# A change to a kernel

A Trainium2 kernel in raw Bass. Each change is traced through the code before it is run; then its result is given, and at the end why.

## The inputs

From the reference program:

~~~python
D_MODEL = 1024
BATCH = 1
SEQ = 512
DEPTH = 2
CHUNK = 64
Q_BLOCK = 128
PLE_DIM = 256
EPS = 1e-6
NEG_INF = -1e30
SGU_WIDTH = 512
SGU_GROUPS = 4
SGU_GROUP_DIM = SGU_WIDTH // SGU_GROUPS
SGU_BLOCK = 128
POOL_WINDOWS = (2, 4, 8, 16)
POOL_WIDTH = 512
POOL_GROUPS = len(POOL_WINDOWS)
POOL_GROUP_DIM = POOL_WIDTH // POOL_GROUPS
MLA_HEADS = 4
MLA_NOPE = 128
MLA_ROPE = 64
MLA_QK = MLA_NOPE + MLA_ROPE
MLA_V = 128
MLA_WIDTH = MLA_HEADS * MLA_V
MLA_Q_RANK = 256
MLA_KV_RANK = 128
ROPE_THETA = 10000.0
SB_HEADS = 4
SB_HEAD_DIM = 128
SB_WIDTH = SB_HEADS * SB_HEAD_DIM
N_BRANCH = 4
IN_SIZES = (SGU_WIDTH, SGU_WIDTH, SGU_WIDTH,
            POOL_WIDTH, POOL_WIDTH,
            MLA_Q_RANK, MLA_KV_RANK, MLA_ROPE, MLA_WIDTH,
            SB_WIDTH, SB_WIDTH, SB_WIDTH, SB_WIDTH,
            N_BRANCH * D_MODEL)
N_IN = sum(IN_SIZES)
kernel_name = 'hybrid_gated_parallel_streaming_block'
~~~

The reference program's inputs, by name, type and shape:

~~~text
x: float32 [1, 512, 1024]
p: float32 [2, 1, 512, 256]
positions: int32 [1, 512]
norm_g: float32 [2, 1024]
w_in: float32 [2, 1024, 9664]
ln_v_g: float32 [2, 512]
ln_v_b: float32 [2, 512]
sgu_w: float32 [2, 4, 128, 128]
sgu_b: float32 [2, 4, 128]
w_a_out: float32 [2, 512, 1024]
pool_w: float32 [2, 4, 128, 128]
pool_scale: float32 [2, 512]
w_b_out: float32 [2, 512, 1024]
cq_norm_g: float32 [2, 256]
w_uq: float32 [2, 256, 768]
ckv_norm_g: float32 [2, 128]
w_ukv: float32 [2, 128, 1024]
q_norm_g: float32 [2, 192]
k_norm_g: float32 [2, 192]
w_c_out: float32 [2, 512, 1024]
w_d_out: float32 [2, 512, 1024]
w_o: float32 [2, 1024, 1024]
w_ple: float32 [2, 256, 1024]
ple_norm_g: float32 [2, 1024]
w_ple_gate: float32 [2, 1024, 1024]
~~~

## The kernel

This version passes the check below. Parts that the changes do not touch are left out, as marked.

~~~python
from contextlib import ExitStack
import numpy as np
import concourse.bass as bass
from concourse import mybir
F32 = mybir.dt.float32
F32R = mybir.dt.float32r
BF16 = mybir.dt.bfloat16
I32 = mybir.dt.int32
ALU = mybir.AluOpType
ACT = mybir.ActivationFunctionType
AXIS_X = mybir.AxisListType.X
P = 128
D_MODEL, SEQ, DEPTH = 1024, 512, 2
KD = D_MODEL // P
TB = SEQ // P
# ... lines 16 to 18 left out
HALF = ROPE // 2
QK = P + ROPE
EPS = 1e-6
NEG = -1e30
# ... lines 23 to 26 left out
LAT = 448
PAIR = 2
# ... lines 29 to 34 left out
RING = 4
def chunk_order():
# ... lines 37 to 49 left out
        d, e = 2 * i, 2 * i + 1
        names += ([f"gc{d}", f"gc{e}"] if i else []) + [f"yc{i}", f"ga{d}", f"gd{d}", f"yad{d}", f"ga{e}", f"gd{e}", f"yad{e}"]
# ... lines 52 to 57 stand in the diff
    made, at = {}, 0
    for name, width in parts:
# ... lines 60 to 64 left out
CC, CONSTS = columns(("ident", P), ("ones", P), ("negtri", P), ("neg_i", P), ("mask_c", P), ("mask_d", P),
# ... lines 66 to 70 left out
ROW_AT = {3: 0, 2: 512, 0: 896, 1: 1024}
COL_AT = {0: 0, 1: 512, 3: 896, 2: 1024}
TRI = 1280
WINDOW_BANKS, MIX_BANKS, BZ_BANKS, K_BANK = (4, 5, 6, 0), (0, 2, 3, 4), (7, 1, 6, 5), (6, 4)
MERGE_BANKS = (4, 5, 6, 0, 1, 2, 3, 7)
PIECES = ((0, 512), (512, 1024), (1024, TRI))
GROUPS = ((3,), (2, 0), (1,))
# ... lines 78 to 80 left out
def after(n):
    assert n >= 0
    return n + 1
# ... lines 84 to 89 left out
def build(nc, x_in, p_in, pos_in, w_in, par_in, rows_in, const_in, out):
    ctx = ExitStack()
    with ctx:
        def sb(name, shape, dt=F32):
            return ctx.enter_context(nc.sbuf_tensor(name, shape, dt))
# ... lines 95 to 99 left out
        h_hi = sb("h_hi", [P, KD * SEQ], F32R)
        h_lo = sb("h_lo", [P, KD * SEQ], F32R)
        act_at = (nc.sbuf_base + 31) // 32 * 32
        sb("act", [P, 4 * WIDE])
# ... lines 104 to 112 stand in the diff
        edge_lo = sb("edge_lo", [P, G * PAD], F32R)
        cs_tok = sb("cs_tok", [P, TB, 2, HALF])
        gain_row = sb("gain_row", [P, 2, 2, HALF])
        q_cos = sb("q_cos", [P, TB, 2, HALF])
# ... lines 117 to 128 left out
        def plan(start, stop, *items):
            made, o = [], start * K
            for name, shape, dt in items:
                made.append(at(name, o, [P, *shape], dt))
                o += -(-int(np.prod(shape)) * 4 // 32) * 32
            assert o <= stop * K <= ARENA, (items, o)
            return made
        act_hi = at("act_hi", 0, [P, 2 * WIDE], F32R, act_at)
        act_lo = at("act_lo", 2 * WIDE * 4, [P, 2 * WIDE], F32R, act_at)
        pooled_t = at("pooled_t", 0, [P, WIDE], F32, act_at)
# ... lines 139 to 144 stand in the diff
        vn_hi, vn_lo, rows = plan(36, 58, ("vn_hi", [TB, SEQ], F32R), ("vn_lo", [TB, SEQ], F32R),
                                  ("rows", [3, SEQ], F32))
        lat_t, krs, r_b, n_t, xh = plan(
            58, 79, ("lat_t", [TB, 3 * P], F32), ("krs", [TB, 2, HALF], F32), ("r_b", [SEQ], F32),
# ... lines 149 to 157 left out
        c_st, e_pad, u_pad, edge = plan(
# ... lines 159 to 164 left out
        kn_hi, kn_lo, qn_hi, qn_lo, kr_hi, kr_lo, qr_hi, qr_lo = plan(
# ... lines 166 to 177 left out
        dq_hi, dq_lo, dk_hi, dk_lo, z_s, sp, s_hi, s_lo, sz_a, sz_d = plan(
# ... lines 179 to 183 left out
        (m_part,) = plan(72, 76, ("m_part", [2, SEQ], F32))
        (th,) = plan(77, 85, ("th", [4, SEQ], F32))
        (e,) = plan(0, 16, ("e", [KD, SEQ], F32))
        p_raw, p_hi = plan(16, 24, ("p_raw", [2, SEQ], F32), ("p_hi", [2, SEQ], F32R))
# ... lines 188 to 193 stand in the diff
        def banks(b, n, width):
            return ps[:, b * 512:(b + n) * 512].rearrange("p (b c) -> p b c", b=n)[:, :, 0:width]
        def sem(name):
            return ctx.enter_context(nc.semaphore(name))
        def sems(names):
            return [sem(n) for n in names.split()]
        x_loaded = [sem(f"x_loaded{d}") for d in range(KD)]
        pos_loaded, par_loaded, const_loaded, rows_loaded, p_loaded, out_stored = sems(
            "pos_loaded par_loaded const_loaded rows_loaded p_loaded out_stored")
        first_hi_made, first_lo_made, last_half = sems("first_hi_made first_lo_made last_half")
        raw_loaded = [sem(f"raw_loaded{s}") for s in range(RING)]
# ... lines 205 to 207 left out
        ones_made, consts_made, rope_args, rope_sines, cs_ready, cs_taken = sems(
            "ones_made consts_made rope_args rope_sines cs_ready cs_taken")
        hx_hi_made, hx_made, n_squared, n_summed, n_total, n_var, n_root, n_diag, rb_ready, rb_made = sems(
# ... lines 211 to 213 left out
        lat_squared, lat_var, lat_root, lat_scaled, lat_taken, lat_ready, lat_hi_made, lat_made = sems(
            "lat_squared lat_var lat_root lat_scaled lat_taken lat_ready lat_hi_made lat_made")
        ln_var, ln_root, ln_taken, ln_scaled, vn_hi_made, ln_made = sems(
            "ln_var ln_root ln_taken ln_scaled vn_hi_made ln_made")
        bx_hi_made, bx_made, v_ready, v_hi_made, v_made = sems("bx_hi_made bx_made v_ready v_hi_made v_made")
        w_ready, pool_hi_made, pool_made, p_ready, pooled, bz_tanh, b_made, b_hi_made, act_b_made = sems(
            "w_ready pool_hi_made pool_made p_ready pooled bz_tanh b_made b_hi_made act_b_made")
        mix_ready, mix_taken, krr_made = sems("mix_ready mix_taken krr_made")
        k_ready, k_squared, q_squared, q_taken, qk_var, qk_root, k_made, q_rotated = sems(
            "k_ready k_squared q_squared q_taken qk_var qk_root k_made q_rotated")
        t_ready, t_hi_made, t_made = sems("t_ready t_hi_made t_made")
        s_ready, s_max, exp_made, p_made, pt_ready, pt_hi_made, pt_made, oc_ready, oc_gated, oc_hi_made, act_c_made = sems(
# ... lines 226 to 238 stand in the diff
            c = l * PARAMS + PC[name].start + i
            return par[:, c:c + 1]
        def sm(name, i=None, n=1):
            s = SM[name]
            return small[:, s] if i is None else small[:, s.start + i:s.start + i + n]
        def by_head(t, block):
            return t.rearrange("p (h t c) -> p h t c", h=G, t=TB)[:, :, block, :]
        def tile(t, i, n=SEQ):
            return t[:, i * n:(i + 1) * n]
        def number(l, name):
            return l * CHUNKS + AT[name]
        def end_of(l, name):
            c = number(l, name)
            return slot_done[c % RING], c // RING + 1
# ... lines 253 to 258 left out
        def gathered(l, name):
            kind, i = name.rstrip("0123456789"), name.lstrip("abcdefghijklmnopqrstuvwxyz")
            i = int(i) if i else 0
            to = w_raw_t[number(l, name) % RING]
            flat = to[:].rearrange("p k c -> p (k c)")
            by_rows = to[:].rearrange("p (k s) c -> p k s c", k=2)
            w = w_in[l * SOURCES:(l + 1) * SOURCES]
            whole = {"bz": lambda: S_BZ[i], "cz": lambda: S_CZ[i], "gb": lambda: S_M1 + 3 * i,
                     "gc": lambda: S_M1 + 3 * i + 1, "ga": lambda: S_M2 + 3 * i, "gd": lambda: S_M2 + 3 * i + 1,
                     "yad": lambda: S_M2 + 3 * i + 2, "dq": lambda: S_H2 + 6 * i, "dk": lambda: S_H2 + 6 * i + 1,
                     "au": lambda: S_H2 + 6 * i + 3, "az": lambda: S_H2 + 6 * i + 4, "dz": lambda: S_H2 + 6 * i + 5,
                     "wo": lambda: S_WO + i, "ple": lambda: S_PLE + i, "gate": lambda: S_GATE + i}
            if kind in whole:
                return [(to[:], w[whole[kind]()])]
            if kind == "mix":
                return [(to[:, 0:G, :], w[S_MIX, :, 0:G, :])]
            if kind in ("yb", "yc"):
                first = G if kind == "yc" else 0
                return [(to[:, G * u:G * u + G, :], w[S_M1 + 3 * (2 * i + u) + 2, :, first:first + G, :])
                        for u in range(2)]
            if kind == "vp":
                return [(to[:, 0:G, :], w[S_V, :, 0:G, :])] + [
                    (to[:, G + g, :], w[S_HEAD + 4 * g, :, 5, :]) for g in range(G)]
            if kind == "kq":
                parts = []
                for h in range(PAIR):
                    s = S_HEAD + 4 * (PAIR * i + h)
                    for k in range(2):
                        o = k * PAIR * QK + h * QK
                        parts.append((flat[:, o:o + P], w[s, :, k, :]))
                        parts.append((flat[:, o + P:o + QK], w[s, :, 2 + k, 0:ROPE]))
                    o = 2 * PAIR * QK + h * P
                    parts.append((flat[:, o:o + P], w[s, :, 4, :]))
                return parts
            rows_of = slice(2 * i, 2 * i + 2)
            sources = {"lat": range(S_LAT, S_LAT + 4), "av": (S_AV, S_AV + 1, S_AV + 2, S_AV3), "bx": S_BX,
                       "dv": range(S_H2 + 2, S_H2 + 2 + 6 * G, 6)}[kind]
            return [(by_rows[:, :, s, :], w[c, :, rows_of, :]) for s, c in enumerate(sources)]
# ... lines 297 to 305 left out
        def _(sync):
            def load(l, name):
                c = number(l, name)
                if c >= RING:
                    sync.wait_ge(slot_done[c % RING], c // RING)
                for to, part in gathered(l, name):
                    sync.dma_start(to, part).then_inc(raw_loaded[c % RING], 16)
            def load_x(d):
                sync.dma_start(tile(x, d), x_in[:, d * SEQ:(d + 1) * SEQ]).then_inc(x_loaded[d], 16)
# ... lines 315 to 339 stand in the diff
                sync.dma_start(out[:, d * SEQ:(d + 1) * SEQ], tile(x, d)).then_inc(out_stored, 16)
# ... lines 341 to 347 left out
        def _(pool):
# ... lines 349 to 374 left out
        def _(pe):
# ... lines 376 to 379 left out
            def mm3(o, a_hi, a_lo, b_hi, b_lo, first=True, last=True, skip=False):
                pe.matmul(o, a_hi, b_hi, start=first, stop=False, skip_group_check=skip)
                pe.matmul(o, a_hi, b_lo, start=False, stop=False, skip_group_check=skip)
                return pe.matmul(o, a_lo, b_hi, start=False, stop=last, skip_group_check=skip)
# ... lines 384 to 424 left out
            def rope_rows(l):
                pe.wait_ge(gain_diag, after(l))
                pe.matmul(bank(2, P), ones[:], gain_d[:], start=True, stop=True).then_inc(gain_ready, 1)
                if l == 0:
                    pe.wait_ge(rope_sines, after(0))
                    for t in range(TB):
                        last = pe.transpose(ps[:, 512 + t * P:512 + (t + 1) * P], tile(cs_t, t, P), ident[:])
# ... lines 432 to 438 stand in the diff
                o = b * 512
                ch = slice(g * P, (g + 1) * P)
                pe.matmul(ps[:, o + PAD:o + BAND], bx_hi[:, 0, ch], m[:, PAD:BAND], start=True, stop=False,
                          skip_group_check=True)
                pe.matmul(ps[:, o + PAD:o + BAND], bx_lo[:, 0, ch], m[:, PAD:BAND], start=False, stop=False,
                          skip_group_check=True)
                mm3(ps[:, o:o + PAD], bx_hi[:, 0, ch], bx_lo[:, 0, ch], tile(edge_hi, g, PAD), tile(edge_lo, g, PAD),
                    False, False, True)
                for t in range(1, TB):
# ... lines 448 to 450 left out
                    last = pe.matmul(q, bx_lo[:, t, ch], m[:, 0:n], start=False, stop=t == TB - 1,
                                     skip_group_check=True)
# ... lines 453 to 458 left out
            def front(l):
                hx_hi, hx_lo = act_hi, act_lo
                for i in range(4):
                    if i == 3 and l:
                        norm_sums(l)
                    project_rows(l, f"lat{i}", i, hx_hi, hx_lo, 0, LAT, norm_sums if i == 3 and l == 0 else None)
                pe.wait_ge(n_var, after(l))
                project_rows(l, "av0", 0, hx_hi, hx_lo, 4)
# ... lines 467 to 473 stand in the diff
                pe.wait_ge(rb_made, after(l))
# ... lines 475 to 532 left out
            def scores(n):
                for h in range(PAIR):
                    for b in (3, 2, 0, 1):
                        s = 3 * h * 512 + ROW_AT[b]
                        keys = (b + 1) * P
                        mm3(ps[:, s:s + keys], qn_hi[:, h, b * P:keys], qn_lo[:, h, b * P:keys], kn_hi[:, h, 0:keys],
                            kn_lo[:, h, 0:keys], b != 0, False, True)
                for b in (3, 2, 0, 1):
                    keys = (b + 1) * P
                    for q, k in ((qr_hi, kr_hi), (qr_hi, kr_lo), (qr_lo, kr_hi)):
# ... lines 543 to 557 stand in the diff
                for kb in (0, 1, 3, 2):
                    for qb in range(kb, TB):
                        o = sc + COL_AT[kb] + (qb - kb) * P
# ... lines 561 to 563 left out
            def attend(n, head, b):
                pe.wait_ge(pt_made, after(n))
                at_ = (G + head) * SEQ
# ... lines 567 to 638 left out
            def stick_scores(n):
                pe.wait_ge(dq_made, after(n))
# ... lines 641 to 653 stand in the diff
                    for qb in range(kb, TB):
                        o = COL_AT[kb] + (qb - kb) * P
                        i = ROW_AT[qb] + kb * P
                        last = pe.transpose(ps[:, o:o + P], sp[:, i:i + P], ident[:])
                last.then_inc(at_ready, 1)
            def stick_attend(n, head):
                pe.wait_ge(a_split, after(n))
                if head:
                    pe.wait_ge(act_d_made, after(n - 1))
# ... lines 663 to 675 left out
            def heads_d(l):
                n0 = l * G
# ... lines 678 to 739 left out
            def tail(l):
                n0 = l * KD
# ... lines 742 to 758 left out
                pe.wait_ge(p_split, after(l))
                for d in range(KD):
                    if d % 4 == 0:
                        w_hi, w_lo = chunk(l, f"ple{d // 4}")
                    if d >= 2:
                        pe.wait_ge(e_taken, after(n0 + d - 2))
                    b = 4 + d % 2
                    mm3(bank(b), w_hi[:, d % 4 * 2, :], w_lo[:, d % 4 * 2, :], p_hi[:, 0, :], p_lo[:, 0, :], True,
                        False)
# ... lines 768 to 775 stand in the diff
                        pe.wait_ge(e_taken, after(n0 + 6 + d))
                    elif d == 2:
                        pe.wait_ge(o_root, after(l))
                    elif d >= 4:
                        pe.wait_ge(gate_scaled, after(n0 + d - 4))
# ... lines 781 to 799 left out
        def _(act):
            made = [0]
            def weights_up_to(l, name, ahead=0):
                stop = min(number(l, name) + ahead + 1, DEPTH * CHUNKS)
                for c in range(made[0], stop):
                    s, n = c % RING, width(ORDER[c % CHUNKS])
                    act.wait_ge(raw_loaded[s], loaded_at[c])
                    act.activation(w_hi_t[s][:, 0:n, :], w_raw_t[s][:, 0:n, :], ACT.Copy).then_inc(w_hi_made, 1)
                made[0] = max(made[0], stop)
            def gained(l, d):
                act.activation(tile(act_hi, d), tile(x, d), ACT.Copy, scale=col(l, "norm", d)).then_inc(hx_hi_made, 1)
                if l or d > 1:
# ... lines 812 to 820 stand in the diff
                if d:
                    gained(0, d)
                else:
                    act.activation(tile(act_hi, 0), tile(x, 0), ACT.Copy, scale=col(0, "norm", 0)).then_inc(hx_hi_made, 1)
                    act.wait_ge(raw_loaded[0], loaded_at[0])
                    act.activation(w_hi_t[0][:, 0:4, :], w_raw_t[0][:, 0:4, :], ACT.Copy).then_inc(first_hi_made, 1)
                    act.activation(w_hi_t[0][:, 4:8, :], w_raw_t[0][:, 4:8, :], ACT.Copy).then_inc(w_hi_made, 1)
                    made[0] = 1
                    act.activation(n_sq[:, 0, :], tile(x, 0), ACT.Square).then_inc(n_squared, 1)
                if d in (2, 4, 6):
                    weights_up_to(0, f"lat{d // 2}")
            def front(l):
                act.wait_ge(*end_of(l, "lat0"))
                weights_up_to(l, "lat3")
                act.wait_ge(*end_of(l, "lat1"))
                weights_up_to(l, "av0")
# ... lines 837 to 841 left out
                for t in range(TB):
                    act.activation(lat_sq[:, t, 0:2 * P], bank(t, 2 * P), ACT.Square, accum_out=sm("lat_sum", t))
                    last = act.activation(lat_sq[:, t, 2 * P:3 * P], ps[:, t * 512 + 2 * P:t * 512 + 3 * P], ACT.Square,
                                          accum_out=sm("lat_sum", TB + t))
                last.then_inc(lat_squared, 1)
                weights_up_to(l, "av2")
                act.wait_ge(lat_var, after(l))
                act.activation(sm("lat_root"), sm("lat_sum"), ACT.Sqrt).then_inc(lat_root, 1)
                if l == 0:
                    act.wait_ge(rope_args, after(0))
                    act.activation(cs_t[:], turns[:], ACT.Sin).then_inc(act_step, 1)
                    act.wait_ge(act_step, 1)
                    act.activation(cs_t[HALF:ROPE, :], ang[HALF:ROPE, :], ACT.Sin).then_inc(rope_sines, 1)
                    act.wait_ge(rope_sines, after(0))
                act.wait_ge(*end_of(l, "av0"))
                weights_up_to(l, "av3")
                act.wait_ge(*end_of(l, "av1"))
                weights_up_to(l, "bx0")
                act.wait_ge(rb_ready, after(l))
                act.activation(r_b[:], bank(0), ACT.Copy).then_inc(rb_made, 1)
                for k in range(KD):
                    act.wait_ge(h_scaled, after(l * KD + k))
                    act.activation(tile(h_hi, k), n_t[:, k % 2, :], ACT.Copy).then_inc(h_hi_made, 1)
                    if k == 3:
                        act.wait_ge(*end_of(l, "av2"))
                        weights_up_to(l, "bx1")
                act.wait_ge(*end_of(l, "av3"))
# ... lines 869 to 871 left out
                act.wait_ge(*end_of(l, "bx0"))
                weights_up_to(l, "bx3")
                def norm_high(t):
                    act.wait_ge(ln_scaled, after(l * TB + t))
                    act.activation(vn_hi[:, t, :], xh[:, t, :], ACT.Copy).then_inc(vn_hi_made, 1)
# ... lines 877 to 932 left out
            def exponentials(n, h):
                sc = 3 * h * 512
# ... lines 935 to 942 left out
            def keys_high(n, h):
                act.wait_ge(pt_ready, after(n))
                sc = 3 * h * 512
# ... lines 946 to 1007 left out
            def heads_d(l):
                for i in range(4):
                    act.wait_ge(*end_of(l, f"dv{i}"))
                    if i == 3:
                        for t in range(TB):
                            act.activation(by_head(d_hi[:], t), bank(t).rearrange("p (h c) -> p h c", h=G),
                                           ACT.Copy).then_inc(dv_hi_made, 1)
# ... lines 1015 to 1018 left out
                act.wait_ge(*end_of(l, "au0"))
# ... lines 1020 to 1028 stand in the diff
                        act.wait_ge(act_step, k)
                        act.activation(z_s[:, a:b], z_s[:, a:b], ACT.Exp, scale=-1.0).then_inc(act_step, 1)
                        exps.append(own.next())
                    for (a, b), k in zip(PIECES, exps):
                        act.wait_ge(act_step, k)
                        act.activation(z_s[:, a:b], z_s[:, a:b], ACT.Ln, bias=1.0).then_inc(z_log, 1)
# ... lines 1035 to 1083 left out
            def tail(l):
                n0 = l * KD
# ... lines 1086 to 1114 left out
            own = Steps(act_step)
# ... lines 1116 to 1124 left out
        def _(dve):
            step = Steps(dve_step)
            def settle(op):
                op.then_inc(dve_step, 1)
                dve.wait_ge(dve_step, step.next())
            def low(o, src, hi_part):
                return dve.tensor_tensor(o, src, hi_part.bitcast(F32), ALU.subtract)
            def gained_low(o, src, gain, hi_part):
                return dve.scalar_tensor_tensor(o, src, gain, hi_part.bitcast(F32), ALU.mult, ALU.subtract)
            def gained(l, d):
                n = l * KD + d
                dve.wait_ge(hx_hi_made, after(n))
                gained_low(tile(act_lo, d), tile(x, d), col(l, "norm", d), tile(act_hi, d)).then_inc(hx_made, 1)
                dve.wait_ge(n_squared, after(n))
                if d == 0:
                    dve.tensor_copy(n_acc[:], n_sq[:, 0, :]).then_inc(n_summed, 1)
                else:
                    dve.wait_ge(n_summed, after(n - 1))
                    dve.tensor_tensor(n_acc[:], n_acc[:], n_sq[:, d % 2, :], ALU.add).then_inc(n_summed, 1)
# ... lines 1144 to 1152 stand in the diff
                settle(dve.memset(u_pad[:], 0.0))
                settle(dve.tensor_copy(e_pad[:, 0:P], ident[:]))
                settle(dve.tensor_tensor_scan(u_pad[:, PAD:], ones[:, 0:1].to_broadcast([P, BAND]), e_pad[:], 0.0,
# ... lines 1156 to 1177 left out
            def rope_rest():
                for part in TWO_PI:
                    settle(dve.scalar_tensor_tensor(ang[:], turns[:], -part, ang[:], ALU.mult, ALU.add))
            def rope_arguments():
                settle(dve.tensor_scalar(ang[:], ang[:], PI_IN, -PI_IN, ALU.min, ALU.max))
                settle(dve.tensor_scalar(turns[:], ang[:], -1.0, None, ALU.mult))
                settle(dve.tensor_tensor(turns[:], turns[:], ang[:], ALU.max))
                dve.tensor_scalar(turns[:], turns[:], -1.0, float(np.pi / 2), ALU.mult, ALU.add).then_inc(rope_args, 1)
# ... lines 1186 to 1191 stand in the diff
            dve.wait_ge(first_hi_made, after(0))
            low(w_lo_t[0][:, 0:4, :], w_raw_t[0][:, 0:4, :], w_hi_t[0][:, 0:4, :]).then_inc(first_lo_made, 1)
            dve.wait_ge(n_squared, after(0))
            dve.tensor_copy(n_acc[:], n_sq[:, 0, :]).then_inc(n_summed, 1)
            for d in range(1, KD):
                gained(0, d)
                if d % 2 == 0:
                    i = d // 2
# ... lines 1200 to 1206 stand in the diff
                    gain_diag, 1)
                dve.tensor_scalar(sm("pool_gain"), par[:, l * PARAMS + PC["pool"].start:l * PARAMS + PC["pool"].stop],
                                  0.5, None, ALU.mult)
            def over(t, shape, axis):
                return t.unsqueeze(axis).broadcast_to(shape)
            def front(l):
                dve.wait_ge(n_total, after(l))
                dve.tensor_scalar(sm("v"), ps[:, 7 * 512:7 * 512 + TB], 1.0 / D_MODEL, EPS, ALU.mult, ALU.add).then_inc(
                    n_var, 1)
                dve.wait_ge(n_var, after(l))
                dve.tensor_scalar(sm("eps_v"), sm("v"), EPS, None, ALU.mult)
# ... lines 1218 to 1229 stand in the diff
                dve.scalar_tensor_tensor(sm("lat_sum", TB, TB), sm("lat_sum", TB, TB), 1.0 / P, sm("eps_v"), ALU.mult,
                                         ALU.add).then_inc(lat_var, 1)
                dve.wait_ge(lat_root, after(l))
                settle(dve.reciprocal(sm("lat_inv"), sm("lat_root")))
                lat = banks(0, TB, LAT)
# ... lines 1235 to 1238 left out
                dve.tensor_tensor(krs[:].rearrange("p t a c -> p t (a c)"), lat[:, :, 3 * P:LAT],
                                  over(sm("r"), [P, TB, ROPE], 2), ALU.mult).then_inc(lat_taken, 1)
                dve.wait_ge(lat_taken, after(l))
                flat = krs[:].rearrange("p t a c -> p (t a c)")
                settle(dve.tensor_tensor(n_t[:, 0, 0:TB * ROPE], flat, flat, ALU.mult))
                settle(dve.tensor_reduce(sm("kr_sum"), n_t[:, 0, 0:TB * ROPE].rearrange("p (t c) -> p t c", t=TB),
                                         AXIS_X, ALU.add))
                dve.wait_ge(rb_made, after(l))
                for k in range(KD + 1):
                    if k < KD:
                        if k > 1:
                            dve.wait_ge(h_made, after(l * KD + k - 2))
                        dve.scalar_tensor_tensor(n_t[:, k % 2, :], tile(x, k), col(l, "norm", k), r_b[:], ALU.mult,
                                                 ALU.mult).then_inc(h_scaled, 1)
                    if k:
                        dve.wait_ge(h_hi_made, after(l * KD + k - 1))
                        low(tile(h_lo, k - 1), n_t[:, (k - 1) % 2, :], tile(h_hi, k - 1)).then_inc(h_made, 1)
# ... lines 1256 to 1300 left out
                def rope_tables():
# ... lines 1302 to 1304 left out
                    full, part = [P, TB, 2, HALF], [P, TB, HALF]
# ... lines 1306 to 1347 left out
                for g, b in enumerate(MIX_BANKS):
# ... lines 1349 to 1352 left out
                    dve.tensor_tensor(mix_t[:, g, :].rearrange("p (t s) -> p t s", t=TB),
                                      bank(b).rearrange("p (t s) -> p t s", t=TB),
                                      over(rows[:, 2, g * P:(g + 1) * P], [P, TB, P], 1), ALU.add).then_inc(mix_taken, 1)
# ... lines 1356 to 1358 left out
            def branch_b(l, d, b):
# ... lines 1360 to 1364 left out
                dve.scalar_tensor_tensor(merged[:, d, :], th_b[:, d % 2, :], 1.0, bank(b), ALU.add, ALU.mult).then_inc(
                    yb_taken, 1)
# ... lines 1367 to 1373 stand in the diff
                        last = dve.tensor_tensor(sm("bias", h * TB + b), sm("top", h * TB + b),
                                                 sm("neg_rq", b * PAIR + h), ALU.mult)
# ... lines 1376 to 1384 left out
            def keys_low(n, h):
                sc = 3 * h * 512
# ... lines 1387 to 1455 left out
            def query_d(l, head):
                dve.wait_ge(*end_of(l, f"dq{head}"))
                settle(dve.tensor_scalar(dq_hi[:], bank(4), Q_SCALE_D, None, ALU.mult))
                gained_low(dq_lo[:], bank(4), Q_SCALE_D, dq_hi[:]).then_inc(dq_made, 1)
            def key_d(n):
                dve.wait_ge(dk_hi_made, after(n))
                low(dk_lo[:], bank(5), dk_hi[:]).then_inc(dk_made, 1)
            def heads_d(l):
                for t in range(TB):
                    dve.wait_ge(dv_hi_made, after(l * TB + t))
                    low(by_head(d_lo[:], t), bank(t).rearrange("p (h c) -> p h c", h=G), by_head(d_hi[:], t)).then_inc(
                        dv_made, 1)
                query_d(l, 0)
# ... lines 1469 to 1474 stand in the diff
                        for q in GROUPS[k]:
                            back = slice(ROW_AT[q] + (q + 1) * P - 1, ROW_AT[q] - 1 if ROW_AT[q] else None, -1)
                            last = dve.tensor_tensor_scan(past[:, back], ones[:, 0:1].to_broadcast([P, (q + 1) * P]),
                                                          sp[:, back], 0.0, ALU.mult, ALU.add)
                        settle(last)
                        dve.tensor_tensor(sp[:, a:b], ps[:, a:b], past[:, a:b], ALU.subtract).then_inc(past_made, 1)
                    dve.wait_ge(az_tanh, after(n))
                    dve.scalar_tensor_tensor(sz_a[:], sz_a[:], 1.0, bank(7), ALU.add, ALU.mult).then_inc(az_taken, 1)
# ... lines 1483 to 1502 left out
            def merge(l):
# ... lines 1504 to 1509 left out
                for i in range(KD // 2):
                    at_ = [MERGE_BANKS[(12 * i + u) % 8] for u in range(12)]
# ... lines 1512 to 1529 left out
            def tail(l):
                n0 = l * KD
                for d in range(KD):
                    dve.wait_ge(*end_of(l, f"wo{d}"))
                    dve.tensor_tensor(tile(x, d), tile(x, d), bank(d % 4), ALU.add).then_inc(x_moved, 1)
                    dve.wait_ge(x_moved, after(n0 + d))
                    settle(dve.tensor_scalar(tile(h_hi, d), tile(x, d), col(l, "ple", d), None, ALU.mult))
                    gained_low(tile(h_lo, d), tile(x, d), col(l, "ple", d), tile(h_hi, d)).then_inc(ple_hx_made, 1)
                    dve.wait_ge(o_squared, after(n0 + d))
                    if d == 0:
                        dve.tensor_copy(o_acc[:], o_sq[:, 0, :]).then_inc(o_summed, 1)
                    else:
                        dve.wait_ge(o_summed, after(n0 + d - 1))
                        dve.tensor_tensor(o_acc[:], o_acc[:], o_sq[:, d % 2, :], ALU.add).then_inc(o_summed, 1)
                    if d == 1:
# ... lines 1545 to 1550 stand in the diff
                if l + 1 < DEPTH:
                    gain_rows(l + 1)
                def weighed(d):
                    t = o_t[:, d % 2, :]
                    dve.wait_ge(gate_tanh, after(n0 + d))
                    dve.wait_ge(e_taken, after(n0 + KD - 1))
                    settle(dve.scalar_tensor_tensor(t, t, 1.0, e[:, d, :], ALU.add, ALU.mult))
                    dve.scalar_tensor_tensor(tile(x, d), t, 0.5, tile(x, d), ALU.mult, ALU.add).then_inc(x_made, 1)
                def last_tile(d):
                    for u, b in enumerate((7, 3)):
                        c = slice(u * SEQ // 2, (u + 1) * SEQ // 2)
                        t, to, from_e = o_t[:, d % 2, c], tile(x, d)[:, c], e[:, d, c]
# ... lines 1563 to 1595 left out
def blocks(w):
# ... lines 1597 to 1601 left out
def weight_chunks(w, l):
    w_in = w["w_in"][l]
    def part(start, i=0, n=P):
# ... lines 1605 to 1632 left out
def constants():
# ... lines 1634 to 1638 left out
    parts = dict(
        ident=(row == col), ones=np.ones((P, P)), negtri=-1.0 * (row >= col), neg_i=NEG * (row == col),
        mask_c=(col // 64 > row // 64), mask_d=(row >= col),
        keep=(row < P // 2),
# ... lines 1643 to 1674 left out
~~~

## The check

Each version is built for the chip and then run in the instruction-level simulator with its race detector on. The run must end, and the outputs must be finite and agree with the reference within bounds. A version can fail by a data race, a semaphore race, a deadlock, NaN or inf, wrong values, a read of memory that it has not written, or a refusal by the build. The simulator fills memory that was never written with NaN and refuses most reads of bytes that still belong to an earlier tile.

## Change 1, to the kernel above

~~~diff
--- before.py
+++ after.py
@@ -52,6 +52,7 @@
     names += [f"wo{d}" for d in range(KD)] + ["ple0", "ple1"] + [f"gate{d}" for d in range(KD)]
     return names
 ORDER = chunk_order()
+ROWS_BY = "av3"
 AT = {name: j for j, name in enumerate(ORDER)}
 CHUNKS = len(ORDER)
 def columns(*parts):
@@ -104,9 +105,8 @@
         w_hi_t = [sb(f"w_hi{s}", [P, 8, P], F32R) for s in range(RING)]
         ident = sb("ident", [P, P])
         ones = sb("ones", [P, P])
-        neg_i = sb("neg_i", [P, P], BF16)
-        mask_c = sb("mask_c", [P, P], BF16)
-        mask_d = sb("mask_d", [P, P], BF16)
+        ones_r = sb("ones_r", [P, P], F32R)
+        mask_d = sb("mask_d", [P, P])
         keep = sb("keep", [P, 1])
         window = sb("window", [P, G * BAND], F32R)
         edge_hi = sb("edge_hi", [P, G * PAD], F32R)
@@ -139,6 +139,7 @@
         sz_b = at("sz_b", 2 * WIDE * 4, [P, WIDE], F32, act_at)
         bx_hi, bx_lo = plan(0, 16, ("bx_hi", [TB, SEQ], F32R), ("bx_lo", [TB, SEQ], F32R))
         n_sq, n_acc, n_r = plan(24, 32, ("n_sq", [2, SEQ], F32), ("n_acc", [SEQ], F32), ("n_r", [SEQ], F32))
+        n_hi, n_lo = plan(24, 28, ("n_hi", [SEQ], F32R), ("n_lo", [SEQ], F32R))
         cqn_hi, cqn_lo, ckvn_hi, ckvn_lo = plan(
             24, 36, ("cqn_hi", [2, SEQ], F32R), ("cqn_lo", [2, SEQ], F32R), ("ckvn_hi", [SEQ], F32R),
             ("ckvn_lo", [SEQ], F32R))
@@ -188,6 +189,7 @@
         (p_lo,) = plan(32, 36, ("p_lo", [2, SEQ], F32R))
         o_acc, o_sq, o_r, o_t = plan(72, 84, ("o_acc", [SEQ], F32), ("o_sq", [2, SEQ], F32), ("o_r", [SEQ], F32),
                                      ("o_t", [2, SEQ], F32))
+        o_hi, o_lo = plan(80, 84, ("o_hi", [SEQ], F32R), ("o_lo", [SEQ], F32R))
         ps = ctx.enter_context(nc.psum_tensor("ps", [P, 8 * 512], F32))
         def bank(b, n=512):
             return ps[:, b * 512:b * 512 + n]
@@ -226,13 +228,13 @@
             "s_ready s_max exp_made p_made pt_ready pt_hi_made pt_made oc_ready oc_gated oc_hi_made act_c_made")
         gb_tanh, yb_ready, yb_taken, cz_tanh, cz_taken = sems("gb_tanh yb_ready yb_taken cz_tanh cz_taken")
         dv_hi_made, dv_made, dq_made, dk_hi_made, dk_made = sems("dv_hi_made dv_made dq_made dk_hi_made dk_made")
-        z_ready, z_log, past_made, a_exp, at_ready, a_made, a_split, od_ready, od_gated, od_hi_made, act_d_made = sems(
-            "z_ready z_log past_made a_exp at_ready a_made a_split od_ready od_gated od_hi_made act_d_made")
+        z_ready, z_masked, z_log, past_made, a_exp, at_ready, a_made, a_split, od_ready, od_gated, od_hi_made, act_d_made = sems(
+            "z_ready z_masked z_log past_made a_exp at_ready a_made a_split od_ready od_gated od_hi_made act_d_made")
         az_tanh, az_taken, a_gated, a_hi_made, act_a_made, dz_tanh, dz_taken = sems(
             "az_tanh az_taken a_gated a_hi_made act_a_made dz_tanh dz_taken")
         g_tanh, y_ready, y_taken, m_done = sems("g_tanh y_ready y_taken m_done")
-        x_moved, ple_hx_made, o_squared, o_summed, o_total, o_root, o_inv, p_split = sems(
-            "x_moved ple_hx_made o_squared o_summed o_total o_root o_inv p_split")
+        x_moved, ple_hx_made, o_squared, o_summed, o_split, o_total, o_root, o_inv, p_split = sems(
+            "x_moved ple_hx_made o_squared o_summed o_split o_total o_root o_inv p_split")
         e_ready, e_taken, gate_scaled, gate_tanh, x_made = sems("e_ready e_taken gate_scaled gate_tanh x_made")
         block = ctx.enter_context(nc.Block())
         def col(l, name, i=0):
@@ -315,25 +317,28 @@
             load_x(0)
             sync.wait_ge(par_loaded, 16)
             load_x(1)
-            for d in range(2, 4):
-                load_x(d)
+            load(0, "lat1")
+            sync.wait_ge(raw_loaded[1], 32)
+            load_x(2)
+            load_x(3)
             for i in range(2, 4):
                 load(0, f"lat{i}")
                 load_x(2 * i)
                 load_x(2 * i + 1)
+            load(0, "av0")
             sync.dma_start(freq[:], const_in[:, CC["inv_win"].start:CONSTS]).then_inc(pos_loaded, 16)
             sync.dma_start(pos_i[:], pos_in.partition_broadcast(P)).then_inc(pos_loaded, 16)
             sync.dma_start(c_st[:], const_in).then_inc(const_loaded, 16)
             for l in range(DEPTH):
                 for name in ORDER:
-                    if name == "av0":
+                    if name == ROWS_BY:
                         if l:
                             sync.wait_ge(*end_of(l - 1, "wo7"))
                         sync.dma_start(rows[:], rows_in[l].partition_broadcast(P)).then_inc(rows_loaded, 16)
                     if name == "wo0":
                         sync.wait_ge(act_a_made, after(l * G + G - 1))
                         sync.dma_start(p_raw[:], p_in[l]).then_inc(p_loaded, 16)
-                    if l or not name.startswith("lat"):
+                    if l or not (name.startswith("lat") or name == "av0"):
                         load(l, name)
             for d in range(KD - 1):
                 sync.wait_ge(x_made, after((DEPTH - 1) * KD + d))
@@ -432,7 +437,7 @@
                     last.then_inc(cs_ready, 1)
             def wake():
                 pe.wait_ge(ones_made, after(0))
-                for _ in range(15):
+                for _ in range(18):
                     pe.matmul(ps[:, 7 * 512:7 * 512 + P], ones[:], ones[:], start=True, stop=True)
             def windows(l, g, b):
                 m = tile(window, g, BAND)
@@ -467,7 +472,8 @@
                 project_rows(l, "av1", 1, hx_hi, hx_lo, 4)
                 pe.wait_ge(n_diag, after(l))
                 pe.wait_ge(lat_taken, after(l))
-                pe.matmul(bank(0), ones[:], n_r[:], start=True, stop=True).then_inc(rb_ready, 1)
+                pe.matmul(bank(0), ones_r[:], n_hi[:], start=True, stop=False)
+                pe.matmul(bank(0), ones_r[:], n_lo[:], start=False, stop=True).then_inc(rb_ready, 1)
                 project_rows(l, "av2", 2, hx_hi, hx_lo, 4)
                 rope_rows(l)
                 project_rows(l, "av3", 3, hx_hi, hx_lo, 4)
@@ -543,15 +549,10 @@
                         for h in range(PAIR):
                             s = 3 * h * 512 + ROW_AT[b]
                             at_ = slice(h * ROPE, (h + 1) * ROPE)
-                            pe.matmul(ps[:, s:s + keys], q[at_, b * P:keys], k[at_, 0:keys], start=False, stop=False,
-                                      skip_group_check=True)
-                for h in range(PAIR):
-                    for b in (3, 2, 0, 1):
-                        s = 3 * h * 512 + ROW_AT[b] + b * P
-                        last = pe.matmul(ps[:, s:s + P], neg_i[:], mask_c[:], start=False, stop=True,
-                                         skip_group_check=True)
-                        if b != 2:
-                            last.then_inc(s_ready, 1)
+                            last = pe.matmul(ps[:, s:s + keys], q[at_, b * P:keys], k[at_, 0:keys], start=False,
+                                             stop=q is qr_lo, skip_group_check=True)
+                            if q is qr_lo and b != 2:
+                                last.then_inc(s_ready, 1)
             def to_keys(n, h):
                 sc = 3 * h * 512
                 pe.wait_ge(p_made, after(n))
@@ -641,13 +642,10 @@
                 pe.wait_ge(dk_made, after(n))
                 for b in (3, 2, 0, 1):
                     s, keys = ROW_AT[b], (b + 1) * P
-                    mm3(ps[:, s:s + keys], tile(dq_hi, b, P), tile(dq_lo, b, P), dk_hi[:, 0:keys], dk_lo[:, 0:keys],
-                        b != 0, False, True)
-                for b in (3, 2, 0, 1):
-                    c = ROW_AT[b] + b * P
-                    last = pe.matmul(ps[:, c:c + P], mask_d[:], neg_i[:], start=False, stop=True,
-                                     skip_group_check=True)
-                last.then_inc(z_ready, 1)
+                    last = mm3(ps[:, s:s + keys], tile(dq_hi, b, P), tile(dq_lo, b, P), dk_hi[:, 0:keys],
+                               dk_lo[:, 0:keys], b != 0, True, True)
+                    if b != 2:
+                        last.then_inc(z_ready, 1)
             def stick_keys(n):
                 pe.wait_ge(a_exp, after(n * 3 + 2))
                 for kb in (0, 1, 3, 2):
@@ -768,8 +766,9 @@
                     last = mm3(bank(b), w_hi[:, d % 4 * 2 + 1, :], w_lo[:, d % 4 * 2 + 1, :], p_hi[:, 1, :],
                                p_lo[:, 1, :], False, True)
                     last.then_inc(done(l, f"ple{d // 4}") if d % 4 == 3 else e_ready, 1)
-                pe.wait_ge(o_summed, after(n0 + KD - 1))
-                pe.matmul(bank(6), ones[:], o_acc[:], start=True, stop=True).then_inc(o_total, 1)
+                pe.wait_ge(o_split, after(l))
+                pe.matmul(bank(6), ones_r[:], o_hi[:], start=True, stop=False)
+                pe.matmul(bank(6), ones_r[:], o_lo[:], start=False, stop=True).then_inc(o_total, 1)
                 pe.wait_ge(ple_hx_made, after(n0 + KD - 1))
                 for d in range(KD):
                     if d < 2:
@@ -812,9 +811,8 @@
                     act.wait_ge(n_summed, after(l * KD + d - 2))
                 act.activation(n_sq[:, d % 2, :], tile(x, d), ACT.Square).then_inc(n_squared, 1)
             act.dma_start(par[:], par_in).then_inc(par_loaded, 16)
-            for i in range(2):
-                for to, part in gathered(0, f"lat{i}"):
-                    act.dma_start(to, part).then_inc(raw_loaded[i], 16)
+            for to, part in gathered(0, "lat0"):
+                act.dma_start(to, part).then_inc(raw_loaded[0], 16)
             act.wait_ge(par_loaded, 16)
             for d in range(KD):
                 act.wait_ge(x_loaded[d], 16)
@@ -1020,9 +1018,9 @@
                 weights_up_to(l, "au0", 3)
                 for head in range(G):
                     n = l * G + head
-                    act.wait_ge(z_ready, after(n))
                     magnitudes, exps = [], []
-                    for a, b in PIECES:
+                    for k, (a, b) in enumerate(PIECES):
+                        act.wait_ge(z_masked, after(n * 3 + k))
                         act.activation(z_s[:, a:b], ps[:, a:b], ACT.Abs).then_inc(act_step, 1)
                         magnitudes.append(own.next())
                     for (a, b), k in zip(PIECES, magnitudes):
@@ -1144,9 +1142,9 @@
             def constants_taken():
                 dve.wait_ge(const_loaded, 16)
                 dve.tensor_copy(ident[:], c_st[:, CC["ident"]])
-                for t, name in ((neg_i, "neg_i"), (mask_c, "mask_c"), (mask_d, "mask_d"), (keep, "keep")):
-                    last = dve.tensor_copy(t[:], c_st[:, CC[name]])
-                last.then_inc(consts_made, 1)
+                dve.tensor_copy(keep[:], c_st[:, CC["keep"]])
+                settle(dve.tensor_tensor(mask_d[:], c_st[:, CC["mask_d"]], c_st[:, CC["ident"]], ALU.subtract))
+                dve.tensor_scalar(mask_d[:], mask_d[:], -1.0, -NEG, ALU.add, ALU.mult).then_inc(consts_made, 1)
                 dve.wait_ge(consts_made, after(0))
             def window_tables():
                 dve.memset(e_pad[:], 0.0)
@@ -1186,6 +1184,7 @@
             dve.memset(eps[:], EPS)
             dve.memset(ones[:], 1.0).then_inc(ones_made, 1)
             dve.wait_ge(ones_made, after(0))
+            dve.tensor_copy(ones_r[:], ones[:])
             dve.wait_ge(par_loaded, 16)
             dve.wait_ge(hx_hi_made, after(0))
             gained_low(tile(act_lo, 0), tile(x, 0), col(0, "norm", 0), tile(act_hi, 0)).then_inc(hx_made, 1)
@@ -1200,7 +1199,6 @@
                     dve.wait_ge(w_hi_made, after(i))
                     low(w_lo_t[i][:], w_raw_t[i][:], w_hi_t[i][:]).then_inc(first_lo_made, 1)
             rope_turns()
-            rope_rest()
             def gain_rows(l):
                 dve.tensor_scalar(gain_d[:, 0:ROPE], ident[:, 0:ROPE], col(l, "qr"), None, ALU.mult)
                 dve.tensor_scalar(gain_d[:, ROPE:P], ident[:, 0:ROPE], col(l, "kr"), None, ALU.mult).then_inc(
@@ -1218,12 +1216,14 @@
                 if l == 0:
                     constants_taken()
                     gain_rows(0)
+                    rope_rest()
+                    rope_arguments()
                 dve.wait_ge(n_root, after(l))
                 settle(dve.reciprocal(sm("r"), sm("root")))
-                dve.tensor_tensor(n_r[:].rearrange("p (t s) -> p t s", t=TB), over(ident[:], [P, TB, P], 1),
-                                  over(sm("r"), [P, TB, P], 2), ALU.mult).then_inc(n_diag, 1)
-                if l == 0:
-                    rope_arguments()
+                settle(dve.tensor_tensor(n_r[:].rearrange("p (t s) -> p t s", t=TB), over(ident[:], [P, TB, P], 1),
+                                         over(sm("r"), [P, TB, P], 2), ALU.mult))
+                settle(dve.tensor_copy(n_hi[:], n_r[:]))
+                low(n_lo[:], n_r[:], n_hi[:]).then_inc(n_diag, 1)
                 dve.wait_ge(lat_squared, after(l))
                 dve.scalar_tensor_tensor(sm("lat_sum", 0, TB), sm("lat_sum", 0, TB), 1.0 / (2 * P), sm("eps_v"),
                                          ALU.mult, ALU.add)
@@ -1367,7 +1367,11 @@
             def maxima(n, h):
                 sc = 3 * h * 512
                 for k, blocks in enumerate(GROUPS):
-                    dve.wait_ge(s_ready, after(n * 3 + k))
+                    dve.wait_ge(s_ready, after((n - h) * 3 + 2 * k + h))
+                    for b in blocks:
+                        o = sc + ROW_AT[b] + b * P + P // 2
+                        last = dve.memset(ps[0:P // 2, o:o + P // 2], NEG)
+                    settle(last)
                     for b in blocks:
                         s = sc + ROW_AT[b]
                         settle(dve.tensor_reduce(sm("top", h * TB + b), ps[:, s:s + (b + 1) * P], AXIS_X, ALU.max))
@@ -1469,6 +1473,13 @@
                 key_d(l * G)
                 for head in range(G):
                     n = l * G + head
+                    for k, blocks in enumerate(GROUPS):
+                        dve.wait_ge(z_ready, after(n * 3 + k))
+                        for b in blocks:
+                            own = ps[:, ROW_AT[b] + b * P:ROW_AT[b] + (b + 1) * P]
+                            last = dve.tensor_tensor(own, own, mask_d[:], ALU.add)
+                        last.then_inc(z_masked, 1)
+                    dve.wait_ge(z_masked, after(n * 3 + 2))
                     for k, (a, b) in enumerate(PIECES):
                         dve.wait_ge(z_log, after(n * 3 + k))
                         settle(dve.scalar_tensor_tensor(sp[:, a:b], ps[:, a:b], 0.0, z_s[:, a:b], ALU.max, ALU.add))
@@ -1545,6 +1556,9 @@
                         dve.wait_ge(p_loaded, (l + 1) * 16)
                         settle(dve.tensor_copy(p_hi[:], p_raw[:]))
                         low(p_lo[:], p_raw[:], p_hi[:]).then_inc(p_split, 1)
+                dve.wait_ge(o_summed, after(n0 + KD - 1))
+                settle(dve.tensor_copy(o_hi[:], o_acc[:]))
+                low(o_lo[:], o_acc[:], o_hi[:]).then_inc(o_split, 1)
                 dve.wait_ge(o_root, after(l))
                 dve.reciprocal(o_r[:], o_r[:]).then_inc(o_inv, 1)
                 dve.wait_ge(o_inv, after(l))
~~~

### Trace

1. Hunks in order.
- `ROWS_BY = "av3"` is added.
- `neg_i` and `mask_c` go, `mask_d` becomes fp32, `ones_r` [P,P] F32R is added (about +256 bytes per partition).
- `n_hi/n_lo` are placed at 24–28 K and `o_hi/o_lo` at 80–84 K.
- Semaphores `z_masked` and `o_split` are added.
- Sync queue: `lat1` moves here with a wait on `raw_loaded[1]`; `av0` is loaded early; `rows` is loaded before `av3`.
- PE: 18 wake matmuls; split `n` and `o` sums in banks 0 and 6; mask matmuls removed, with `s_ready` and `z_ready` on other matmuls.
- ACT: only `lat0` is loaded here; `z_masked` is waited per piece.
- DVE: the `mask_d` arithmetic, `ones_r`, rope calls moved, splits, a PSUM memset in `maxima`, mask adds in `heads_d`.

2. `n_hi/n_lo`. `n_sq` is [2,512] fp32 = 4096 bytes at 24 K, so `n_hi` covers its first half and `n_lo` its second; `n_r` is at 30–32 K and disjoint. Could an `n_sq` read be pending? The writes come after `dve.wait_ge(n_total, after(l))`, hence after the sum of squares. `cqn_hi` also lies at 24 K. ACT passes `act.wait_ge(rb_ready, after(l))`, an increment on the second matmul, but the writer of `cqn_hi` is in left-out lines. `n_r`, inside `cqn_lo`, already needed the same PE-read ordering. PE reads after `n_diag`, now on the `n_lo` write. No fault shown.

3. `o_hi/o_lo` lie exactly on `o_t` (80–84 K). Is `o_t` live? PE reads the split and raises `o_total`; then come `o_root`, `o_inv` and the gates, which fill `o_t` from that root. The earlier tenant `th` (77–85 K) belongs to the merge. `o_split` rises once per layer, and the wait is `after(l)`: 1, then 2. DVE's prior wait, `o_summed` at `n0 + KD - 1`, is on its own adds, so no loop forms. The F32R operands are both F32R and the ones are exact, so hi + lo keeps the precision.

4. `ones_r`. It is written by `dve.tensor_copy(ones_r[:], ones[:])` behind the `ones_made` wait. PE first reads it after `n_diag`, a later DVE instruction on a queue the Trainium skill calls strict FIFO, with many settled waits in between. Written before read.

5. Space: +256 bytes. The total cannot be formed because `ARENA` is in left-out lines.

6. `mask_d` values. The constant is (row ≥ col); minus the identity it is (row > col). Then (x − 1)·1e30 gives 0 for row > col and −1e30 for row ≤ col. The old product `mask_d.T @ neg_i` gave NEG where column ≥ row. Identical. The subtract is settled before the in-place scale, and `consts_made` sits on the scale.

7. `scores`. Order is b = 3, 2, 0, 1, then three operand pairs, then h. Increments fall on `qr_lo` with b ≠ 2: b3h0, b3h1, b0h0, b0h1, b1h0, b1h1, counts 1 to 6. The waits `after((n - h) * 3 + 2 * k + h)` for n = 0 are 1, 3, 5; for n = 1, h = 1 they are 2, 4, 6; for n = 2, h = 0 they are 7, 9, 11. All match. Could DVE's memset meet PE in one bank? For h = 0: b3 is bank 0, b2 and b0 share bank 1, b1 is bank 2. At count 1 PE has left bank 0; at count 3 it has left bank 1, since b2 precedes b0. For h = 1 the banks are 3 to 5. No conflict.

8. Mask by memset. For b = 2, h = 0: o = 512 + 256 + 64 = 832, partitions 0–63, columns 832–895. The old `mask_c` was (col//64 > row//64), the same quarter. The memset is fp32 into PSUM, which VectorE may write, and is settled before the reduce. The first `s_ready` now precedes the remaining rope matmuls; whether a left-out writer leaned on the earlier order cannot be read here.

9. `stick_scores` and `z_masked`. `z_ready` rises after b = 3, 0, 1: three per head. DVE waits `n*3+k`+1: head 0 has 1, 2, 3; head 3 of layer 0 has 10, 11, 12. It adds the mask to columns 384–511, 768–895 with 896–1023, then 1152–1279. One PSUM input and one SBUF input is legal. ACT's piece k lies in bank k and waits on `z_masked` k, so Abs on bank 0 overlaps only DVE adds on banks 1 and 2. DVE formerly waited for `z_log`, which needed `z_ready`, so the new DVE wait adds no cycle. Removing ACT's `z_ready` wait is covered, since `z_masked` follows it.

10. Rope moves. `rope_rest` and `rope_arguments` keep their order after `rope_turns`; `rope_args` still rises once. ACT's wait is met earlier.

11. Early `av0`. It is chunk 4 in slot 0, so sync waits `slot_done[0] >= 1`, that is, `lat0` done. That needs x tiles 0 and 1 and the ACT-queue weights, all issued before. Constants and positions are loaded after; DVE's `rope_turns` follows the d loop. No cycle. `av0` is skipped later by the changed condition, so no double load. `rows` later keeps its `wo7` wait.

12. `lat1` on sync. `load(0, "lat1")` runs `for to, part in gathered(l, name): sync.dma_start(to, part).then_inc(raw_loaded[c % RING], 16)`. For kind "lat", `sources` is `range(S_LAT, S_LAT + 4)`: four DMAs, c = 1, so `raw_loaded[1]` goes to 64. The next line is `sync.wait_ge(raw_loaded[1], 32)`. All four are in flight when the wait is entered; nothing separates the second from the third.

13. Which increments meet 32? Are the first two DMAs certain to supply it? The Trainium skill says completion is not FIFO per issuing engine, and that with DMAs in flight sharing one semaphore a multiple of 16 can be reached by a later DMA's engine increments. So any pair, or partial counts of all four, can reach 32. That is a wait which different increments can meet.

14. Does anything close it? ACT's `loaded_at[1]` wait is the full count, so the data are safe; the half wait only holds back `load_x(2)` and what is queued behind it. That makes it harmless for values, but the increments remain unordered with the wait. Other printed waits differ: `par_loaded` at 16 covers one DMA, each x tile has its own `x_loaded`, and `rows_loaded` is separated by a layer. No printed line closes it.

15. Weighing. Values, banks and the other counts hold as far as printed. The one open place is the half-count wait of step 12: four DMAs on one semaphore, waited at 32 of 64, very early in the run. It is present on every schedule if the detector judges the order of the increments. The doubt is whether the simulator treats same-queue DMAs as ordered. The forecast is a semaphore race on `raw_loaded[1]`.

Verdict before the run: it fails with a semaphore race (chance of passing: 38 in 100).

### Result

The version failed with a semaphore race.

~~~text
SemaphoreRace: SP (I-162) waits for semaphore $118 raw_loaded1 >= 32, which can be met by SP (I-157) (incremented it to 16), SP (I-158) (incremented it to 32) and also by SP (I-159) (incremented it to 48), SP (I-160) (incremented it to 64): on hardware the wait may pass after either.
~~~

## Trying a fix

Steps 12 and 13 found it: I-157 to I-160 are the four `lat1` DMAs, and I-159 and I-160 can also satisfy I-162's wait for 32. The wait must count all four, 64; that still holds back `load_x(2)`. No other printed wait counts part of a batch.

~~~diff
--- before.py
+++ after.py
@@ -319,5 +319,5 @@
             load_x(1)
             load(0, "lat1")
-            sync.wait_ge(raw_loaded[1], 32)
+            sync.wait_ge(raw_loaded[1], 64)
             load_x(2)
             load_x(3)
~~~

Four DMAs of 16 give exactly 64, so every increment in flight is needed. The next ones on `raw_loaded[1]`, for `av1`, are issued by sync after this wait, hence ordered behind it. The four DMAs wait for nothing later, so no deadlock arises. No space changes. The remaining risk is a fault hidden by this early stop, in the new PSUM masking or the overlaid split tiles; their printed counts and orders hold. Chance of passing: 85 in 100.

The patched version passed the check.

The run confirms that a wait for 64 removes the race and that no second fault was hidden; the patched version was not run on a chip. The patch cures the fault. It gives up part of the pacing: `load_x(2)` now waits for all of `lat1`, not half. A wait for 32 issued between the second and third DMAs would keep the half count, but it would also hold back the last two DMAs of `lat1` (not run). That `av1` uses slot 1 next rests on the left-out chunk order.

## Why change 1 failed

The rule that decides the case is in the message ("on hardware the wait may pass after either"). The Trainium skill's page on DMA gives the reason: completion is not FIFO per issuing engine, and DMAs that share a semaphore can fill each other's count. Before the change, `lat1` was issued from ACT and sync had no half-count wait; the printed consumer waits for `loaded_at[c]`.

On a chip. The code indicates only the checker objects: the wait merely delays `load_x(2)`, whose destination is `tile(x, 2)`, and the loads queued behind it, and no printed reader of `lat1` relies on it. Passing early on a chip would only start those loads sooner (not run).

The trace in hindsight. The deciding steps, 12 and 13, hold. The doubt in step 15, whether same-queue DMAs count as ordered, is settled for this wait: this checker treats the increments of these four DMAs as unordered.

Step 14's "full count" for `loaded_at[1]` and step 11's slot 0 for `av0` rest on left-out definitions. Step 8's doubt about the earlier `s_ready` is answered as far as the check goes: the patched version keeps that hunk, and every other hunk of the change apart from the number in the one wait, and it passed.

To carry over. When a load is moved or paced, count the DMAs that raise its semaphore before each wait: a wait below the total of several in-flight DMAs can be met by any of them, even when it protects no data, unless those that it does not count are ordered after the wait or after the increments that it counts.
